# A change to a kernel

A Trainium2 kernel in Tile for eight cores. Each change is traced through the code before it is run; then its result is given, and at the end why.

## The inputs

From the reference program:

~~~python
D_MODEL = 1024
BATCH = 1
SEQ = 256
DEPTH = 2
ATT_HEADS = 8
ATT_KV_HEADS = 2
HEAD_DIM = 64
WINDOW = 128
ATT_BLOCK = 128
ATT_WIDTH = ATT_HEADS * HEAD_DIM
KV_WIDTH = ATT_KV_HEADS * HEAD_DIM
CONV_WIDTH = 512
CONV_K = 3
POOL_SIZES = (2, 4, 8, 16)
POOL_GROUP = 128
POOL_WIDTH = 512
SGU_GROUPS = 4
SGU_CHUNK = 128
SGU_WIDTH = 512
SGU_GROUP = SGU_WIDTH // SGU_GROUPS
N_BRANCH = 4
BRANCH_WIDTH = 512
IN_COLS = ATT_WIDTH + 2 * KV_WIDTH + 3 * CONV_WIDTH + POOL_WIDTH + 2 * SGU_WIDTH + N_BRANCH * D_MODEL
FFN_HIDDEN = 2816
N_EXPERTS = 8
TOP_K = 2
N_DENSE = (DEPTH + 1) // 2
N_MOE = DEPTH // 2
RMS_EPS = 1e-6
NEG_INF = -1e30
kernel_name = "hybrid_gated_multimixer_moe_trunk"
_drawn_inputs = setup_float32
def setup_float32(seed: int = 0) -> dict:
    key = jax.random.key(0)
    ks = jax.random.split(key, 24)
    nrm = lambda k, shape, scale: jax.random.normal(k, shape, jnp.float32) * scale
    gain = lambda k, shape: 1.0 + 0.05 * jax.random.normal(k, shape, jnp.float32)
    return {
        "x": nrm(ks[0], (BATCH, SEQ, D_MODEL), 1.0),
        "ln_mix_g": gain(ks[1], (DEPTH, D_MODEL)),
        "w_in": nrm(ks[2], (DEPTH, D_MODEL, IN_COLS), D_MODEL ** -0.5),
        "attn_sinks": nrm(ks[3], (DEPTH, ATT_HEADS), 1.0),
        "conv_w": nrm(ks[4], (DEPTH, CONV_K, CONV_WIDTH), CONV_K ** -0.5),
        "pool_w": nrm(ks[5], (DEPTH, len(POOL_SIZES), POOL_GROUP, POOL_GROUP), POOL_GROUP ** -0.5),
        "pool_scale": gain(ks[6], (DEPTH, POOL_WIDTH)),
        "sgu_w": nrm(ks[7], (DEPTH, SGU_GROUPS, SGU_CHUNK, SGU_CHUNK), SGU_CHUNK ** -0.5),
        "sgu_b": gain(ks[8], (DEPTH, SGU_GROUPS, SGU_CHUNK)),
        "w_branch": nrm(ks[9], (DEPTH, N_BRANCH, BRANCH_WIDTH, D_MODEL), BRANCH_WIDTH ** -0.5),
        "w_out": nrm(ks[10], (DEPTH, D_MODEL, D_MODEL), D_MODEL ** -0.5),
        "ln_ffn_g": gain(ks[11], (DEPTH, D_MODEL)),
        "dense_w_gate": nrm(ks[12], (N_DENSE, D_MODEL, FFN_HIDDEN), D_MODEL ** -0.5),
        "dense_w_up": nrm(ks[13], (N_DENSE, D_MODEL, FFN_HIDDEN), D_MODEL ** -0.5),
        "dense_w_down": nrm(ks[14], (N_DENSE, FFN_HIDDEN, D_MODEL), FFN_HIDDEN ** -0.5),
        "router_w": nrm(ks[15], (N_MOE, D_MODEL, N_EXPERTS), D_MODEL ** -0.5),
        "router_b": nrm(ks[16], (N_MOE, N_EXPERTS), 0.01),
        "moe_w_gate": nrm(ks[17], (N_MOE, N_EXPERTS, D_MODEL, FFN_HIDDEN), D_MODEL ** -0.5),
        "moe_w_up": nrm(ks[18], (N_MOE, N_EXPERTS, D_MODEL, FFN_HIDDEN), D_MODEL ** -0.5),
        "moe_w_down": nrm(ks[19], (N_MOE, N_EXPERTS, FFN_HIDDEN, D_MODEL), FFN_HIDDEN ** -0.5),
        "ln_final_g": gain(ks[20], (D_MODEL,)),
    }
def setup_float32(seed=0):
    import zlib
    import numpy as np
    out = dict(_drawn_inputs(seed))
    spreads = {}
    factors = {'attn_sinks': 2.871, 'router_b': 6.418}
    for name, (base, spread) in spreads.items():
        noise = np.random.default_rng([zlib.crc32(name.encode()), seed]).standard_normal(out[name].shape)
        drawn = base * np.exp(spread * noise) if base else spread * noise
        out[name] = __import__('jax').numpy.asarray(drawn.astype(out[name].dtype))
    for name, factor in factors.items():
        out[name] = (out[name] * factor).astype(out[name].dtype)
    return out
def setup_inputs():
    return {k: jnp.asarray(v).astype(jnp.bfloat16) for k, v in setup_float32(0).items()}
~~~

## The kernel

This version passes the check below. Parts that the changes do not touch are left out, as marked.

~~~python
import ml_dtypes
import numpy as np
import concourse.bass as bass
from concourse import mybir
F32 = mybir.dt.float32
BF = mybir.dt.bfloat16
ALU = mybir.AluOpType
ACTF = mybir.ActivationFunctionType
AX = mybir.AxisListType
D = 1024
S = 256
IN_COLS = 7936
COL_Q, COL_K, COL_V, COL_C, COL_P, COL_U, COL_SV, COL_G = 0, 512, 640, 768, 2304, 2816, 3328, 3840
# ... lines 14 to 20 stand in the diff
def input_shard_spec():
    return {
        "attn_sinks": (None, ALL),
        "conv_w": (None, None, ALL),
        "pool_w": (None, PAIR, None, "hbm"),
# ... lines 26 to 32 stand in the diff
        "dense_w_up": (None, None, ALL),
        "dense_w_down": (None, ALL, None),
        "moe_w_gate": (None, ALL, None, None),
        "moe_w_up": (None, ALL, None, None),
        "moe_w_down": (None, ALL, None, None),
    }
def _tables():
    p = np.arange(128)[:, None]
    f = np.arange(128)[None, :]
    ident = (p == f).astype(np.float32)
    neg = -1e30
    m_prev = np.where(f > p, 0.0, neg)
    m_cur = np.where(f <= p, 0.0, neg)
# ... lines 46 to 53 stand in the diff
    for w in (2, 4, 8, 16):
        cnt = np.minimum(t + 1, w)
# ... lines 56 to 62 stand in the diff
def kernel(tc, ins, outs):
    nc = tc.nc
    out = outs[0]
    pe, dve, act, pool_e, sp = nc.tensor, nc.vector, nc.scalar, nc.gpsimd, nc.sync
    pid = sp.partition_id()
    tab_np, bands_np, f32_np, sel_np = _tables()
    tab_d = nc.inline_tensor(tab_np, name="tab_c")
    bands_d = nc.inline_tensor(bands_np, name="bands_c")
    f32_d = nc.inline_tensor(f32_np, name="f32_c")
    sel_d = nc.inline_tensor(sel_np, name="sel_c")
# ... lines 73 to 75 left out
    with es:
        cst = es.enter_context(tc.sbuf_pool(name="cst", bufs=1))
        exch = es.enter_context(tc.sbuf_pool(name="exch", bufs=1))
        wts = es.enter_context(tc.sbuf_pool(name="wts", bufs=1))
        wk = es.enter_context(tc.sbuf_pool(name="wk", bufs=1))
        wk2 = es.enter_context(tc.sbuf_pool(name="wk2", bufs=2))
        ps = es.enter_context(tc.psum_pool(name="ps", bufs=1))
        cnt = [0]
        def T(pool, shape, dt=BF, name=None, tag=None, **kw):
            cnt[0] += 1
            nm = f"{name}_{cnt[0]}"
            return pool.tile(shape, dt, name=nm, tag=tag or nm, **kw)
        def mm(dt=F32, shape=None):
# ... lines 89 to 102 stand in the diff
        cc = es.enter_context(tc.collective(replica_groups=[list(range(8))],
                                            shared_outs=[r_br[:], r_mg[:], r_x[:], r_st[:], r_a2a[:]], sems=NSEM))
        nsem = [0]
        es.enter_context(tc.manual_schedule(engines={ET.PE, ET.DVE, ET.Activation, ET.Pool, ET.SP}))
        def send(dst, src, kind):
            sem = cc.sems[nsem[0]]
            nsem[0] += 1
            n = cc.remote_dma_broadcast_einops(dst, src, remote_sem=sem, **kind)
            return sem, n, dst
        def land(tok):
            cc.wait_inc(tok[0], tok[1], acquire=[tok[2]])
        SYNC = mybir.DependencyInfo(mybir.DependencyClass.Sync, mybir.DependencyReason.DATA)
        def load(out_, in_, gate=None):
            i = sp.dma_start(out=out_, in_=in_)
            if gate is not None:
                tc.add_manual_dep(i.ins, gate.ins.name, SYNC, reason="load order")
        def mul(out_, a, b):
            return dve.tensor_tensor(out=out_, in0=a, in1=b, op=ALU.mult)
        XT = 45056 + 19 * 4096
# ... lines 122 to 137 stand in the diff
            pass
        def mix_tiles():
# ... lines 140 to 147 stand in the diff
            src = ins["w_in"][l].rearrange("(k p) c -> p k c", p=128)
            def cols(dst, off, n):
                load(dst, src[:, :, bass.ds(off, n)], gate)
            cols(w.w1[:, :, 0:64], pid * 64 + COL_Q, 64)
            cols(w.w1[:, :, 128:192], (pid // 4) * 64 + COL_K, 64)
            cols(w.w1[:, :, 64:128], pid * 64 + COL_C, 64)
            cols(w.w1[:, :, 192:256], pid * 64 + (COL_C + 512), 64)
            cols(w.w2[:, :, 0:64], (pid // 4) * 64 + COL_V, 64)
            cols(w.w2[:, :, 64:192], (pid // 2) * 128 + COL_P, 128)
# ... lines 157 to 207 stand in the diff
        pool_e.memset(mhalf[:], -0.5)
        zpad = T(cst, [128, 258], name="zpad")
        pool_e.memset(zpad[:], 0.0)
        scrap = T(ps, [128, 512], F32, name="scrap", tag="scrap")
        def warm(n, after=None):
            for _ in range(n):
# ... lines 214 to 219 stand in the diff
            junk = T(wts, [128, D], name="junk", offset=XT + b * 2048)
            act.activation(junk[:], xin[:, b], ACTF.Square, accum_out=ssq[:, b:b + 1])
        for k in range(0, 8, 2):
            tp = mm(BF, [128, 1024])
            for kk in range(2):
                for b in range(2):
                    pe.transpose(tp[:, kk * 256 + b * 128:kk * 256 + b * 128 + 128],
                                 xin[:, b, (k + kk) * 128:(k + kk + 1) * 128], ident)
            for kk in range(2):
                if kk:
                    act.activation(x0g[:, k + kk], tp[:, kk * 256:kk * 256 + 256], ACTF.Copy,
                                   scale=gmixf[:, k + kk:k + kk + 1])
                else:
                    dve.tensor_scalar(out=x0g[:, k + kk], in0=tp[:, kk * 256:kk * 256 + 256],
                                      scalar1=gmixf[:, k + kk:k + kk + 1], scalar2=None, op0=ALU.mult)
        def make_rstd(ssq_ap, out_=None):
            r = out_ if out_ is not None else T(wk2, [128, 2], F32, name="rstd", tag="rstd")
# ... lines 237 to 248 left out
        def ssq_landed():
            s_ = T(wk2, [128, 2], F32, name="ssx", tag="ssx")
            dve.tensor_reduce(out=s_[:], in_=r_st[:].rearrange("p r b -> p b r"), axis=AX.X, op=ALU.add)
            return s_
        xres = T(cst, [128, 256], F32, name="xres")
        xresg = T(cst, [128, 256], F32, name="xresg")
        gowf = T(cst, [128, 4], F32, name="gowf")
        hgow = T(cst, [128, 4], F32, name="hgow")
        snkn = T(cst, [128, 2], F32, name="snkn")
        snkf = T(cst, [128, 2], F32, name="snkf")
        plsf = T(cst, [64, 2], F32, name="plsf")
        rbf = T(cst, [128, 8], F32, name="rbf")
        cvf = T(cst, [128, 2, 3], F32, name="cvf")
        diag = []
        wsT = []
        def layer_consts():
            dve.tensor_copy(snkf[:], snk[:])
# ... lines 266 to 302 stand in the diff
                for k in range(8):
                    pe.matmul(p[:, 0:256], lhsT=w.w1[:, k, i * 128:i * 128 + 128], rhs=xg[:, k, :],
                              start=(k == 0), stop=(k == 7))
                return p
            def vproj(b):
                p = mm()
                for k in range(8):
                    pe.matmul(p[:, 0:256], lhsT=xg[:, k, b * 128:b * 128 + 128], rhs=w.w2[:, k, :],
                              start=(k == 0), stop=(k == 7))
                return p
            if tok is None:
                rstd = make_rstd(ssq[:])
                rbc = make_rbc(rstd)
# ... lines 316 to 318 left out
            else:
                land(tok[0])
                land(tok[1])
                rstd = make_rstd(ssq_landed()[:])
                p1 = proj(0)
                p2 = proj(1)
                rbc = make_rbc(rstd)
            t1 = T(wk, [128, 256], name="t1", tag="t31")
# ... lines 327 to 333 stand in the diff
            sc = sm()
            pe.matmul(sc[:, 0:384], lhsT=ident, rhs=amask, start=True, stop=False)
            pe.matmul(sc[:, 0:128], lhsT=t1[0:64, 0:128], rhs=t2[0:64, 0:128], start=False, stop=False)
            pe.matmul(sc[:, 128:384], lhsT=t1[0:64, 128:256], rhs=t2[0:64, 0:256], start=False, stop=True)
            act.activation(vps[:, 0], pv0[:, 0:256], ACTF.Copy, scale=rstd[:, 0:1])
            mx = T(wk2, [128, 2], F32, name="mx", tag="mx")
            dve.reduce_max(out=mx[:, 0:1], in_=sc[:, 0:128], axis=AX.X)
            dve.reduce_max(out=mx[:, 1:2], in_=sc[:, 128:384], axis=AX.X)
            nm = T(wk2, [128, 2], F32, name="nm", tag="nm")
            dve.tensor_scalar(out=nm[:], in0=mx[:], scalar1=-0.125, scalar2=snkn[:, l:l + 1], op0=ALU.mult, op1=ALU.min)
            pr = T(wk, [128, 384], name="pr", tag="pr")
            sums = T(wk2, [128, 2], F32, name="sums", tag="sums")
            se = T(wk2, [128, 2], F32, name="se", tag="se")
            act.activation(pr[:, 0:128], sc[:, 0:128], ACTF.Exp, bias=nm[:, 0:1], scale=0.125, accum_out=sums[:, 0:1])
            act.activation(pr[:, 128:384], sc[:, 128:384], ACTF.Exp, bias=nm[:, 1:2], scale=0.125,
                           accum_out=sums[:, 1:2])
            act.activation(se[:], nm[:], ACTF.Exp, bias=snkf[:, l:l + 1], scale=1.0)
# ... lines 351 to 356 left out
            dve.tensor_scalar(out=prn[:, 0:128], in0=pr[:, 0:128], scalar1=sums[:, 0:1], scalar2=None, op0=ALU.mult)
            dve.tensor_scalar(out=prn[:, 128:384], in0=pr[:, 128:384], scalar1=sums[:, 1:2], scalar2=None,
                              op0=ALU.mult)
            act.activation(vps[:, 1], pv1[:, 0:256], ACTF.Copy, scale=rstd[:, 1:2])
            pool_e.tensor_tensor(out=zpad[64:128, 2:258], in0=t2[64:128], in1=t3[64:128], op=ALU.mult)
            pp = mm()
            pe.matmul(pp[:, 0:128], lhsT=vps[:, 0, 64:192], rhs=bands[:, 0:128], start=True, stop=True)
            pe.matmul(pp[:, 128:256], lhsT=vps[:, 0, 64:192], rhs=bands[:, 128:256], start=True, stop=False)
            tpp = sm(BF, [128, 1024])
            for i in range(3):
                pe.transpose(tpp[:, i * 128:i * 128 + 128], prn[:, i * 128:i * 128 + 128], ident)
            pT = T(wk, [128, 384], name="pT", tag="pT")
            act.copy(pT[:], tpp[:, 0:384])
            pe.matmul(pp[:, 128:256], lhsT=vps[:, 1, 64:192], rhs=bands[:, 256:384], start=False, stop=True)
            pl = T(wk, [128, 256], name="pl", tag="pl")
            dve.tensor_copy(pl[:], pp[:, 0:256])
            sg = mm()
# ... lines 374 to 380 stand in the diff
                pe.matmul(cp[64:128, 0:256], lhsT=diag[l][64:128, j], rhs=zpad[64:128, j:j + 256],
                          start=(j == 0), stop=(j == 2))
            o = sm()
            pe.matmul(o[0:64, 0:128], lhsT=vps[:, 0, 0:64], rhs=pT[:, 0:128], start=True, stop=True)
            pe.matmul(o[0:64, 128:256], lhsT=vps[:, 0, 0:64], rhs=pT[:, 128:256], start=True, stop=False)
# ... lines 386 to 436 stand in the diff
            return xs, tx, ts, gate
        wfg = T(wts, [128, 8, FH], name="wfg", offset=W_FFN)
        wfu = T(wts, [128, 8, FH], name="wfu", offset=W_FFN + 5632)
        wfd = T(wts, [128, 3, D], name="wfd", offset=W_FFN + 11264)
        def load_ffn_gu(gate):
            load(wfg[:], ins["dense_w_gate"][0].rearrange("(k p) c -> p k c", p=128), gate)
            load(wfu[:], ins["dense_w_up"][0].rearrange("(k p) c -> p k c", p=128), gate)
        def load_ffn_d(gate):
            load(wfd[:, 0:2], ins["dense_w_down"][0, 0:256].rearrange("(k p) c -> p k c", p=128), gate)
            load(wfd[0:96, 2], ins["dense_w_down"][0, 256:352], gate)
        ORDER = [6, 7, 8, 9, 10, 0, 1, 2, 3, 4, 5]
        wgu, wdn = {}, {}
        def load_gu(c, gate=None):
            pair = []
            for q, nm_ in enumerate(("moe_w_gate", "moe_w_up")):
                t = T(wts, [128, 8, 256], name="wgu", offset=WGU + (c * 2 + q) * 4096)
                load(t[:], ins[nm_][0, 0].rearrange("(k p) c -> p k c", p=128)[:, :, c * 256:c * 256 + 256], gate)
                pair.append(t)
            wgu[c] = pair
        def load_dn(c, gate=None):
            t = T(wts, [128, 2, D], name="wdn", offset=c * 4096)
            load(t[:], ins["moe_w_down"][0, 0, c * 256:c * 256 + 256].rearrange("(k p) c -> p k c", p=128), gate)
# ... lines 459 to 532 stand in the diff
            pe.transpose(tpx[:, b * 128:b * 128 + 128], xres[:, b * 128:b * 128 + 128], identf)
        dve.tensor_copy(xrt[:].rearrange("p b d -> p (b d)"), tpx[:, 0:256])
        land(tx)
        lgp = sm()
        for b in range(2):
            for k in range(8):
                pe.matmul(lgp[:, b * 8:b * 8 + 8], lhsT=r_x[:, k, b * 128:b * 128 + 128], rhs=rw[:, k],
                          start=(k == 0), stop=(k == 7))
# ... lines 541 to 550 stand in the diff
        ixf = T(wk, [128, 2, 2], F32, name="ixf")
        msk = T(wk, [128, 2, 8], name="msk")
        oh = T(wk, [128, 2, 8], F32, name="oh")
        cmb = T(wk, [128, 2, 8], F32, name="cmb")
        for b in range(2):
            dve.scalar_tensor_tensor(out=lg[:, b], in0=lgp[:, b * 8:b * 8 + 8], scalar=rstd[:, b:b + 1], in1=rbf[:],
                                     op0=ALU.mult, op1=ALU.add)
# ... lines 558 to 561 left out
        dve.tensor_copy(ixf[:], ix[:, :, 0:2])
        for b in range(2):
            dve.tensor_scalar(out=oh[:, b], in0=iota[:, 0:8], scalar1=ixf[:, b, 0:1], scalar2=None, op0=ALU.is_equal)
        for b in range(2):
            dve.scalar_tensor_tensor(out=msk[:, b], in0=iota[:, 0:8], scalar=ixf[:, b, 1:2], in1=oh[:, b],
                                     op0=ALU.is_equal, op1=ALU.add)
# ... lines 568 to 578 stand in the diff
            dve.scalar_tensor_tensor(out=posw[:, b], in0=pos[:, b * 8:b * 8 + 8], scalar=1.0, in1=sel[:], op0=ALU.mult,
                                     op1=ALU.mult, accum_out=po[:, b:b + 1])
        def gather_rows(c0, n):
            it = iotm[:, c0:c0 + n]
            pb = T(wk, [128, 2, n], name="pb", tag="pb")
            for b in range(2):
                dve.tensor_scalar(out=pb[:, b], in0=it, scalar1=po[:, b:b + 1], scalar2=None, op0=ALU.is_equal)
            hg = T(wk, [128, 8, n], name="hg", tag="hg")
            for k0 in (0, 4):
                q = mm()
                for k in range(4):
                    for b in range(2):
                        pe.matmul(q[:, k * n:k * n + n], lhsT=hn[:, b, k0 + k], rhs=pb[:, b], start=(b == 0),
                                  stop=(b == 1))
                if k0:
                    act.copy(hg[:, 4:8].rearrange("p k n -> p (k n)"), q[:, 0:4 * n])
# ... lines 595 to 598 left out
        def weights_of_combine():
# ... lines 600 to 607 left out
            act.activation(ew[:], dm[:], ACTF.Exp)
            w1t = T(wk, [128, 2], F32, name="w1t")
            dve.tensor_scalar(out=w1t[:], in0=ew[:], scalar1=2.0, scalar2=2.0, op0=ALU.mult, op1=ALU.add)
            dve.reciprocal(out=w1t[:], in_=w1t[:])
            mul(ew[:], ew[:], w1t[:])
            for b in range(2):
                dve.tensor_scalar(out=oh[:, b], in0=iota[:, 0:8], scalar1=ixf[:, b, 0:1], scalar2=w1t[:, b:b + 1],
                                  op0=ALU.is_equal, op1=ALU.mult)
                dve.tensor_scalar(out=cmb[:, b], in0=iota[:, 0:8], scalar1=ixf[:, b, 1:2], scalar2=ew[:, b:b + 1],
                                  op0=ALU.is_equal, op1=ALU.mult)
            dve.tensor_tensor(out=cmb[:], in0=cmb[:], in1=oh[:], op=ALU.add)
            return cmaxi
        def moe_pass(c0, n, ry, first):
            it = iotm[:, c0:c0 + n]
            hg = gather_rows(c0, n)
# ... lines 623 to 633 stand in the diff
                return pw
            def scatter_t(b, pw):
                tq = sm(BF, [128, 1024])
                for e in range(8):
                    pe.transpose(tq[0:n, e * 128:e * 128 + 128], pw[:, e, 0:n], ident)
                act.copy(pwT[0:n, b].rearrange("p e t -> p (e t)"), tq[0:n, :])
            pend = None
            nd = 0
            def down(hts, aa):
                nonlocal nd
                for i, (c, h) in enumerate(hts):
                    for y, o0 in ((y0, 0), (y1, 512)):
# ... lines 646 to 648 left out
            for gi, grp in enumerate(groups):
                hts = [(c, h) for c in grp for h in range(2)]
                pg, pu = mm(), mm()
# ... lines 652 to 673 left out
            ys = T(wk, [128, 8, 128], name="ys", tag="ys")
# ... lines 675 to 703 left out
        ts = send(r_st[:], fst[:], AG)
        tx = send(r_f, fs[:].rearrange("p b d -> p (b d)"), AG)
# ... lines 706 to 713 left out
~~~

## The check

Each version is built for the chip and then run in the instruction-level simulator with its race detector on. The run must end, and the outputs must be finite and agree with the reference within bounds. A version can fail by a data race, a semaphore race, a deadlock, NaN or inf, wrong values, a read of memory that it has not written, or a refusal by the build. The simulator fills memory that was never written with NaN and refuses most reads of bytes that still belong to an earlier tile. Tile gives a tile its slot at its first write; tiles of one tag take their slots in the order in which the code first writes them, while other ready work may be reordered; a deadlock over slots is found when the kernel is built.

## Change 1, to the kernel above

~~~diff
--- before.py
+++ after.py
@@ -14,7 +14,7 @@
 FH = 352
 EH = 2816
 NHT = 22
-CAP = 64
+CAP = 96
 EPS = 1e-6
 ALL = ("core_a", "core_b", "hbm")
 PAIR = ("core_a", "core_b")
@@ -26,7 +26,7 @@
         "pool_scale": (None, ALL),
         "sgu_w": (None, PAIR, None, None),
         "sgu_b": (None, PAIR, None),
-        "w_branch": (None, None, None, ALL),
+        "w_branch": (None, "hbm", None, PAIR),
         "w_out": (None, None, ALL),
         "ln_ffn_g": (None, ALL),
         "dense_w_gate": (None, None, ALL),
@@ -46,8 +46,7 @@
     amask = np.concatenate([m_cur, m_prev, m_cur], axis=1)
     upper = (p <= f).astype(np.float32)
     strict = (p < f).astype(np.float32)
-    ones = np.ones((128, 128), np.float32)
-    tab = np.concatenate([ident, amask, upper, strict, ones], axis=1)
+    tab = np.concatenate([ident, amask, upper, strict], axis=1)
     bands = []
     t = np.arange(256)[None, :]
     s = np.arange(256)[:, None]
@@ -56,7 +55,7 @@
         m = ((s <= t) & (s > t - w)) / cnt - (s == t)
         bands.append(np.concatenate([m[:128, :128], m[:128, 128:], m[128:, 128:]], axis=1))
     bands = np.concatenate(bands, axis=1)
-    f32 = np.concatenate([ident, ones, np.broadcast_to(np.arange(256)[None, :], (128, 256))], axis=1)
+    f32 = np.broadcast_to(np.arange(256)[None, :], (128, 256))
     sel = np.concatenate([np.broadcast_to(np.eye(8)[e][None, :], (128, 8)) for e in range(8)], axis=1)
     return (tab.astype(ml_dtypes.bfloat16), bands.astype(ml_dtypes.bfloat16),
             np.ascontiguousarray(f32, dtype=np.float32), np.ascontiguousarray(sel, dtype=np.float32))
@@ -89,14 +88,13 @@
             return T(ps, shape or [128, 512], dt, name="mm", tag="mm", bufs=4)
         def sm(dt=F32, shape=None):
             return T(ps, shape or [128, 512], dt, name="sm", tag="sm", bufs=2)
-        r_br = T(exch, [128, 8, 512], name="r_br")
-        r_mg = T(exch, [128, 8, 256], name="r_mg")
+        r_br = T(exch, [128, 8, 256], name="r_br")
+        r_mg = T(exch, [128, 2, 8, 256], name="r_mg")
         r_x = T(exch, [128, 8, 256], name="r_x")
         r_st = T(exch, [128, 8, 2], F32, name="r_st")
         r_a2a = T(exch, [128, 8, 256], name="r_a2a")
-        r_xt = r_a2a
-        r_y = r_mg[:].rearrange("p r f -> p (r f)")[:, 0:1024].rearrange("p (r f) -> p r f", r=8)
-        r_f = r_br[:].rearrange("p r f -> p (r f)")[:, 0:2048].rearrange("p (r f) -> p r f", r=8)
+        r_y = r_mg[:].rearrange("p i r f -> p (i r f)")[:, 0:1024].rearrange("p (r f) -> p r f", r=8)
+        r_f = r_br[:]
         AG = dict(repeat="R p f -> S p R f")
         A2A = dict(rearrange="R p S f -> S p R f")
         NSEM = 18
@@ -122,16 +120,17 @@
         xin = T(wts, [128, 2, D], name="xin", offset=XT + 4096)
         for b in range(2):
             load(xin[:, b], ins["x"][0, b * 128:b * 128 + 128])
-        tab = T(cst, [128, 896], name="tab")
-        ident, amask, upper, strict, ones = (tab[:, 0:128], tab[:, 128:512], tab[:, 512:640],
-                                             tab[:, 640:768], tab[:, 768:896])
+        tab = T(cst, [128, 768], name="tab")
+        ident, amask, upper, strict = tab[:, 0:128], tab[:, 128:512], tab[:, 512:640], tab[:, 640:768]
         act.dma_start(out=tab[:], in_=tab_d[:, :])
         gmix = T(cst, [128, 8], name="gmix")
         act.dma_start(out=gmix[:], in_=ins["ln_mix_g"][0].rearrange("(k p) -> p k", p=128),
                       allow_slow_non_contiguous=True)
-        tf = T(cst, [128, 512], F32, name="tf")
-        act.dma_start(out=tf[:], in_=f32_d[:, :])
-        identf, onesf, iota = tf[:, 0:128], tf[:, 128:256], tf[:, 256:512]
+        ones = T(cst, [128, 128], name="ones")
+        dve.memset(ones[:], 1.0)
+        onesf = T(cst, [128, 128], F32, name="onesf")
+        dve.memset(onesf[:], 1.0)
+        identf = T(cst, [128, 128], F32, name="identf")
         W_FFN = 24 * 1024 + 512
         WGU = 22 * 2048
         class MixW:
@@ -140,8 +139,8 @@
             w = MixW()
             w.w1 = T(wts, [128, 8, 384], name="w1", offset=0)
             w.w2 = T(wts, [128, 8, 256], name="w2", offset=6144)
-            w.w3 = T(wts, [128, 8, 4, 128], name="w3", offset=10240)
-            w.wb = T(wts, [128, 2, 8, 128], name="wb", offset=18432)
+            w.w3 = T(wts, [128, 8, 2, 256], name="w3", offset=10240)
+            w.wb = T(wts, [128, 8, 256], name="wb", offset=18432)
             w.wo = T(wts, [128, 8, 128], name="wo", offset=22528)
             return w
         def load_proj(w, l, gate=None):
@@ -157,51 +156,57 @@
             cols(w.w2[:, :, 192:256], pid * 64 + COL_SV, 64)
             cols(w.w1[:, :, 320:384], pid * 64 + (COL_C + 1024), 64)
             cols(w.w1[:, :, 256:320], pid * 64 + COL_U, 64)
-        def load_gates(w, l, gate=None):
+        def load_gates(w, l, j, gate=None):
             src = ins["w_in"][l].rearrange("(k p) c -> p k c", p=128)
-            for n in range(4):
-                load(w.w3[:, :, n, :], src[:, :, bass.ds(pid * 128 + (COL_G + n * 1024), 128)], gate)
+            load(w.w3[:, :, j, :],
+                 src[:, :, bass.ds((pid % 2) * 2048 + (pid // 2) * 256 + (COL_G + j * 1024), 256)], gate)
         def load_branch(w, l, gate=None):
-            for n in range(4):
-                load(w.wb[64 * (n % 2):64 * (n % 2) + 64, n // 2],
-                     ins["w_branch"][l, n].rearrange("(r p) c -> p r c", p=64), gate)
+            for j in range(2):
+                load(w.wb[64 * j:64 * j + 64], ins["w_branch"][l, j].rearrange("(r p) c -> p r c", p=64), gate)
         def load_out(w, l, gate=None):
             load(w.wo[:], ins["w_out"][l].rearrange("(k p) c -> p k c", p=128), gate)
         mw0 = mix_tiles()
         load_proj(mw0, 0)
-        load_gates(mw0, 0)
+        load_gates(mw0, 0, 0)
+        load_gates(mw0, 0, 1)
         load_branch(mw0, 0)
         load_out(mw0, 0)
-        apid = act.partition_id()
+        ppid = pool_e.partition_id()
+        snk = T(cst, [128, 2], name="snk")
+        pool_e.dma_start(out=snk[:], in_=ins["attn_sinks"].rearrange("l h -> h l").broadcast_to([128, 2]),
+                         allow_slow_non_contiguous=True)
+        convw = T(cst, [128, 2, 3], name="convw")
+        pool_e.dma_start(out=convw[64:128], in_=ins["conv_w"].rearrange("l j c -> c l j"),
+                         allow_slow_non_contiguous=True)
+        sgw = T(cst, [128, 2, 128], name="sgw")
+        pool_e.dma_start(out=sgw[:], in_=ins["sgu_w"].rearrange("l g t s -> t (l g) s"))
+        sgb = T(cst, [1, 2, 128], name="sgb")
+        pool_e.dma_start(out=sgb[:], in_=ins["sgu_b"].rearrange("l g t -> g l t"))
+        bands = T(cst, [128, 384], name="bands")
+        pool_e.dma_start(out=bands[:], in_=bands_d[:, bass.ds((ppid // 2) * 384, 384)])
+        plw = T(cst, [128, 2, 64], name="plw")
+        pool_e.dma_start(out=plw[:], in_=ins["pool_w"].rearrange("l g c d -> c (l g) d"))
+        pls = T(cst, [64, 2], name="pls")
+        pool_e.dma_start(out=pls[:], in_=ins["pool_scale"].rearrange("l c -> c l"), allow_slow_non_contiguous=True)
         xown = T(cst, [128, 2, 128], name="xown")
-        act.dma_start(out=xown[:], in_=ins["x"][0].rearrange("(b p) d -> p b d", p=128)[:, :, bass.ds(apid * 128, 128)])
-        bands = T(cst, [128, 384], name="bands")
-        act.dma_start(out=bands[:], in_=bands_d[:, bass.ds((apid // 2) * 384, 384)])
-        convw = T(cst, [128, 2, 3], name="convw")
-        act.dma_start(out=convw[64:128], in_=ins["conv_w"].rearrange("l j c -> c l j"), allow_slow_non_contiguous=True)
-        snk = T(cst, [128, 2], name="snk")
-        act.dma_start(out=snk[:], in_=ins["attn_sinks"].rearrange("l h -> h l").broadcast_to([128, 2]),
-                      allow_slow_non_contiguous=True)
-        sgw = T(cst, [128, 2, 128], name="sgw")
-        act.dma_start(out=sgw[:], in_=ins["sgu_w"].rearrange("l g t s -> t (l g) s"))
-        sgb = T(cst, [1, 2, 128], name="sgb")
-        act.dma_start(out=sgb[:], in_=ins["sgu_b"].rearrange("l g t -> g l t"))
-        plw = T(cst, [128, 2, 64], name="plw")
-        act.dma_start(out=plw[:], in_=ins["pool_w"].rearrange("l g c d -> c (l g) d"))
-        pls = T(cst, [64, 2], name="pls")
-        act.dma_start(out=pls[:], in_=ins["pool_scale"].rearrange("l c -> c l"), allow_slow_non_contiguous=True)
         gow = T(cst, [128, 4], name="gow")
-        act.dma_start(out=gow[:, 0:2], in_=ins["ln_ffn_g"].rearrange("l p -> p l"), allow_slow_non_contiguous=True)
-        act.dma_start(out=gow[:, 2:3], in_=ins["ln_mix_g"][1:2].rearrange("l p -> p l")[bass.ds(apid * 128, 128)],
-                      allow_slow_non_contiguous=True)
         sel = T(cst, [128, 8], F32, name="sel")
-        act.dma_start(out=sel[:], in_=sel_d[:, bass.ds(apid * 8, 8)])
         rw = T(cst, [128, 8, 8], name="rw")
-        act.dma_start(out=rw[:], in_=ins["router_w"][0].rearrange("(k p) e -> p k e", p=128))
         rb = T(cst, [128, 8], name="rb")
-        act.dma_start(out=rb[:], in_=ins["router_b"].broadcast_to([128, 8]))
         gfin = T(cst, [128, 128], name="gfin")
-        act.dma_start(out=gfin[:], in_=ins["ln_final_g"][None, :][:, bass.ds(apid * 128, 128)].broadcast_to([128, 128]))
+        iota = T(cst, [128, 256], F32, name="iota")
+        def late_params(gate):
+            load(xown[:], ins["x"][0].rearrange("(b p) d -> p b d", p=128)[:, :, bass.ds(pid * 128, 128)], gate)
+            sp.dma_start(out=gow[:, 0:2], in_=ins["ln_ffn_g"].rearrange("l p -> p l"), allow_slow_non_contiguous=True)
+            sp.dma_start(out=gow[:, 2:3], in_=ins["ln_mix_g"][1:2].rearrange("l p -> p l")[bass.ds(pid * 128, 128)],
+                         allow_slow_non_contiguous=True)
+        def router_params(gate):
+            load(sel[:], sel_d[:, bass.ds(pid * 8, 8)], gate)
+            load(rw[:], ins["router_w"][0].rearrange("(k p) e -> p k e", p=128), gate)
+            load(rb[:], ins["router_b"].broadcast_to([128, 8]), gate)
+            load(gfin[:], ins["ln_final_g"][None, :][:, bass.ds(pid * 128, 128)].broadcast_to([128, 128]), gate)
+            load(iota[:], f32_d[:, :], gate)
+        late_params(None)
         negid = T(cst, [128, 128], name="negid")
         iotm = T(cst, [128, 256], F32, name="iotm")
         mhalf = T(cst, [128, 2], F32, name="mhalf")
@@ -214,6 +219,7 @@
                 pe.matmul(scrap[:], lhsT=ident, rhs=tab[:, 128:640], start=True, stop=True)
         gmixf = T(cst, [128, 8], F32, name="gmixf")
         dve.tensor_copy(gmixf[:], gmix[:])
+        dve.tensor_copy(identf[:], ident)
         ssq = T(cst, [128, 2], F32, name="ssq")
         x0g = T(wts, [128, 8, 256], name="x0g", offset=XT + 8192)
         for b in range(2):
@@ -266,37 +272,39 @@
             dve.tensor_scalar(out=snkn[:], in0=snk[:], scalar1=-1.0, scalar2=None, op0=ALU.mult)
             dve.tensor_copy(cvf[64:128], convw[64:128])
             dve.tensor_copy(plsf[:], pls[:])
-            dve.tensor_copy(gowf[:, 0:3], gow[:, 0:3])
-            dve.tensor_scalar(out=hgow[:, 0:3], in0=gow[:, 0:3], scalar1=0.5, scalar2=None, op0=ALU.mult)
-            dve.tensor_copy(rbf[:], rb[:])
+            tp_ = sm(BF, [128, 1024])
+            for l in range(2):
+                pe.transpose(tp_[:, l * 128:128 + l * 128], sgw[:, l], ident)
+            for l in range(2):
+                w = T(cst, [128, 128], name="wsT")
+                mul(w[:], tp_[:, l * 128:128 + l * 128], upper)
+                wsT.append(w)
+                dg = T(cst, [128, 3, 64], name="cdiag")
+                for j in range(3):
+                    pool_e.tensor_scalar(out=dg[64:128, j], in0=tab[64:128, 64:128], scalar1=cvf[64:128, l, j:j + 1],
+                                         scalar2=None, op0=ALU.mult)
+                diag.append(dg)
+        def residual_consts():
             tp_ = sm(BF, [128, 1024])
             for b in range(2):
                 pe.transpose(tp_[:, b * 128:b * 128 + 128], xown[:, b], ident)
-            for l in range(2):
-                pe.transpose(tp_[:, 256 + l * 128:384 + l * 128], sgw[:, l], ident)
+            dve.tensor_copy(gowf[:, 0:3], gow[:, 0:3])
+            dve.tensor_scalar(out=hgow[:, 0:3], in0=gow[:, 0:3], scalar1=0.5, scalar2=None, op0=ALU.mult)
             dve.tensor_copy(xres[:], tp_[:, 0:256])
             dve.tensor_scalar(out=xresg[:], in0=xres[:], scalar1=gowf[:, 0:1], scalar2=None, op0=ALU.mult)
-            for l in range(2):
-                w = T(cst, [128, 128], name="wsT")
-                mul(w[:], tp_[:, 256 + l * 128:384 + l * 128], upper)
-                wsT.append(w)
-                dg = T(cst, [128, 3, 64], name="cdiag")
-                for j in range(3):
-                    dve.tensor_scalar(out=dg[64:128, j], in0=tab[64:128, 64:128], scalar1=cvf[64:128, l, j:j + 1],
-                                      scalar2=None, op0=ALU.mult)
-                diag.append(dg)
         def router_consts():
+            dve.tensor_copy(rbf[:], rb[:])
             dve.tensor_scalar(out=negid[:], in0=ident, scalar1=-1024.0, scalar2=None, op0=ALU.mult)
-            dve.tensor_scalar(out=iotm[:], in0=iota, scalar1=-1024.0, scalar2=None, op0=ALU.add)
+            dve.tensor_scalar(out=iotm[:], in0=iota[:], scalar1=-1024.0, scalar2=None, op0=ALU.add)
         def send_stats(sqsrc):
             sq = T(wk, [128, 256], name="sq", tag="sq")
             act.activation(sq[:], sqsrc, ACTF.Square)
             p = sm()
             for b in range(2):
-                pe.matmul(p[:, b:b + 1], lhsT=sq[:, b * 128:b * 128 + 128], rhs=tab[:, 768:769], start=True, stop=True)
+                pe.matmul(p[:, b:b + 1], lhsT=sq[:, b * 128:b * 128 + 128], rhs=ones[:, 0:1], start=True, stop=True)
             st = T(wk, [128, 2], F32, name="st", tag="st")
-            dve.tensor_copy(st[:], p[:, 0:2])
-            return send(r_st[:], st[:], AG)
+            gate = dve.tensor_copy(st[:], p[:, 0:2])
+            return send(r_st[:], st[:], AG), gate
         def mixer(l, xg, tok, w, first_consts, loads):
             def proj(i):
                 p = mm()
@@ -327,7 +335,20 @@
             t2 = T(wk, [128, 256], name="t2", tag="t32")
             t3 = T(wk, [128, 256], name="t3", tag="t33")
             vps = T(wk, [128, 2, 256], name="vps", tag="vps")
-            ybr = T(wk, [128, 2, 256], name="ybr", tag="ybr")
+            ybr = T(wk, [128, 4, 2, 256], name="ybr", tag="ybr")
+            th = T(wk, [128, 2, 2, 256], name="th", tag="ys")
+            gall = T(wk, [128, 2, 2, 256], F32, name="gall", tag="hn")
+            mall = T(wk, [128, 2, 2, 256], F32, name="mall", tag="pwT")
+            def gates(j):
+                p = mm()
+                for i in range(2):
+                    for k in range(8):
+                        pe.matmul(p[:, i * 256:i * 256 + 256], lhsT=w.w3[:, k, j, i * 128:i * 128 + 128],
+                                  rhs=xg[:, k, :], start=(k == 0), stop=(k == 7))
+                g = gall[:, j]
+                for i in range(2):
+                    mul(g[:, i], p[:, i * 256:i * 256 + 256], rbc[:])
+                act.activation(th[:, j], g, ACTF.Tanh, scale=0.5)
             mul(t1[:], p1[:, 0:256], rbc[:])
             mul(t2[:], p2[:, 0:256], rbc[:])
             pv0 = vproj(0)
@@ -374,7 +395,7 @@
             for b in range(2):
                 pe.matmul(sg[0:64, b * 128:b * 128 + 128], lhsT=vps[:, b, 192:256], rhs=wsT[l][:], start=True,
                           stop=False)
-                pe.matmul(sg[0:64, b * 128:b * 128 + 128], lhsT=tab[0:1, 768:832], rhs=sgb[0:1, l], start=False,
+                pe.matmul(sg[0:64, b * 128:b * 128 + 128], lhsT=ones[0:1, 0:64], rhs=sgb[0:1, l], start=False,
                           stop=True)
             cp = mm()
             for j in range(3):
@@ -386,51 +407,51 @@
             pe.matmul(o[0:64, 128:256], lhsT=vps[:, 1, 0:64], rhs=pT[:, 256:384], start=False, stop=True)
             pq = mm()
             pe.matmul(pq[0:64, 0:256], lhsT=plw[:, l], rhs=pl[:], start=True, stop=True)
-            mul(ybr[64:128, 1], sg[0:64, 0:256], t3[0:64])
-            mul(ybr[64:128, 0], cp[64:128, 0:256], t1[64:128])
-            last = act.copy(ybr[0:64, 0], o[0:64, 0:256])
-            act.activation(ybr[0:64, 1], pq[0:64, 0:256], ACTF.Copy, scale=plsf[:, l:l + 1])
-            tb = send(r_br[:], ybr[:].rearrange("p n t -> p (n t)"), AG)
+            mul(ybr[64:128, 0, 1], sg[0:64, 0:256], t3[0:64])
+            mul(ybr[64:128, 0, 0], cp[64:128, 0:256], t1[64:128])
+            act.activation(ybr[0:64, 0, 1], pq[0:64, 0:256], ACTF.Copy, scale=plsf[:, l:l + 1])
+            last = act.copy(ybr[0:64, 0, 0], o[0:64, 0:256])
+            dve.tensor_copy(ybr[64:128, 1:4].rearrange("p s n t -> p s (n t)"),
+                            ybr[64:128, 0:1].rearrange("p s n t -> p s (n t)").broadcast_to([64, 3, 512]))
+            dve.tensor_copy(ybr[0:64, 1:4].rearrange("p s n t -> p s (n t)"),
+                            ybr[0:64, 0:1].rearrange("p s n t -> p s (n t)").broadcast_to([64, 3, 512]))
+            tm = []
+            tb = send(r_br[:], ybr[:].rearrange("p s n t -> p (s n) t"), A2A)
             loads[0](last)
-            th = T(wk, [128, 4, 256], name="th", tag="th")
-            for n in range(4):
-                p = mm()
-                for k in range(8):
-                    pe.matmul(p[:, 0:256], lhsT=w.w3[:, k, n], rhs=xg[:, k, :], start=(k == 0), stop=(k == 7))
-                g = T(wk2, [128, 256], name="g", tag="g")
-                mul(g[:], p[:, 0:256], rbc[:])
-                act.activation(th[:, n], g[:], ACTF.Tanh, scale=0.5)
+            for j in range(2):
+                gates(j)
+            if tok is None:
+                residual_consts()
             land(tb)
-            ups = [mm() for _ in range(4)]
-            for h in range(2):
+            for i in range(2):
+                ups = mm()
                 for r in range(8):
-                    for n in (2 * h, 2 * h + 1):
-                        lo = 64 * (n % 2)
-                        pe.matmul(ups[n][:, 0:256], lhsT=w.wb[lo:lo + 64, h, r],
-                                  rhs=r_br[lo:lo + 64, r, h * 256:h * 256 + 256],
-                                  start=(r == 0), stop=(r == 7))
-            ms = T(wk, [128, 4, 256], F32, name="ms", tag="pwT")
-            for n in range(4):
-                dve.scalar_tensor_tensor(out=ms[:, n], in0=th[:, n], scalar=1.0, in1=ups[n][:, 0:256], op0=ALU.add,
-                                         op1=ALU.mult)
-                if n in (1, 2):
-                    dve.tensor_tensor(out=ms[:, n], in0=ms[:, n - 1], in1=ms[:, n], op=ALU.add)
-            mg = T(wk, [128, 256], name="mg", tag="mg")
-            last = dve.tensor_tensor(out=mg[:], in0=ms[:, 2], in1=ms[:, 3], op=ALU.add)
-            tm = send(r_mg[:], mg[:], AG)
+                    for j in range(2):
+                        pe.matmul(ups[:, j * 256:j * 256 + 256],
+                                  lhsT=w.wb[64 * j:64 * j + 64, r, i * 128:i * 128 + 128],
+                                  rhs=r_br[64 * j:64 * j + 64, r], start=(r == 0), stop=(r == 7))
+                ms = mall[:, i]
+                dve.scalar_tensor_tensor(out=ms, in0=th[:, :, i], scalar=1.0,
+                                         in1=ups[:].rearrange("p (j t) -> p j t", j=2), op0=ALU.add, op1=ALU.mult)
+                mg = T(wk2, [128, 256], name="mg", tag="mg")
+                last = dve.tensor_tensor(out=mg[:], in0=ms[:, 0], in1=ms[:, 1], op=ALU.add)
+                tm.append(send(r_mg[:, i], mg[:], AG))
+            warm(5)
             loads[1](last)
-            land(tm)
             p = mm()
-            for r in range(8):
-                pe.matmul(p[:, 0:256], lhsT=w.wo[:, r], rhs=r_mg[:, r], start=(r == 0), stop=(r == 7))
+            for i in range(2):
+                land(tm[i])
+                for r in range(8):
+                    pe.matmul(p[:, 0:256], lhsT=w.wo[:, 2 * (r // 2) + i], rhs=r_mg[:, i, r],
+                              start=(i == 0 and r == 0), stop=(i == 1 and r == 7))
             return p
         def new_x(src, gcol, nextg):
             xs = T(wk, [128, 256], name="xs", tag="xs")
-            gate = dve.scalar_tensor_tensor(out=xs[:], in0=src, scalar=hgow[:, gcol:gcol + 1], in1=xresg[:],
+            dve.scalar_tensor_tensor(out=xs[:], in0=src, scalar=hgow[:, gcol:gcol + 1], in1=xresg[:],
                                             op0=ALU.mult, op1=ALU.add)
             tx = send(r_x[:], xs[:], AG)
             dve.scalar_tensor_tensor(out=xres[:], in0=src, scalar=0.5, in1=xres[:], op0=ALU.mult, op1=ALU.add)
-            ts = send_stats(xres[:])
+            ts, gate = send_stats(xres[:])
             if nextg is not None:
                 dve.tensor_scalar(out=xresg[:], in0=xres[:], scalar1=gowf[:, nextg:nextg + 1], scalar2=None,
                                   op0=ALU.mult)
@@ -459,74 +480,77 @@
             wdn[c] = t
         p = mixer(0, x0g, None, mw0, True, (load_ffn_gu, load_ffn_d))
         xs, tx, ts, gate = new_x(p[:, 0:256], 0, 2)
-        router_consts()
         mw1 = mix_tiles()
         load_proj(mw1, 1, gate)
-        load_gates(mw1, 1, gate)
+        router_params(gate)
         land(tx)
         land(ts)
         rstd = make_rstd(ssq_landed()[:])
         act_t = []
         rbc = None
+        dacc = [T(ps, [128, 512], F32, name="dacc", tag="y0"), scrap, None, None]
+        def ffn_down(h):
+            n = 128 if h < 2 else 96
+            for j in range(8):
+                pe.matmul(dacc[j // 2][:, (j % 2) * 256:(j % 2) * 256 + 256],
+                          lhsT=wfd[0:n, h, j * 128:j * 128 + 128], rhs=act_t[h][0:n], start=(h == 0), stop=(h == 2))
         for h in range(3):
             n = 128 if h < 2 else 96
-            pg, pu = mm(), mm()
-            for k in range(8):
-                pe.matmul(pg[0:n, 0:256], lhsT=wfg[:, k, h * 128:h * 128 + n], rhs=r_x[:, k], start=(k == 0),
-                          stop=(k == 7))
-            for k in range(8):
-                pe.matmul(pu[0:n, 0:256], lhsT=wfu[:, k, h * 128:h * 128 + n], rhs=r_x[:, k], start=(k == 0),
-                          stop=(k == 7))
+            pgu = mm()
+            pg, pu = pgu[0:n, 0:256], pgu[0:n, 256:512]
+            for dst, wf in ((pg, wfg), (pu, wfu)):
+                for k in range(8):
+                    pe.matmul(dst, lhsT=wf[:, k, h * 128:h * 128 + n], rhs=r_x[:, k], start=(k == 0), stop=(k == 7))
             if rbc is None:
                 rbc = make_rbc(rstd)
             gs = T(wk2, [128, 256], F32, name="gs", tag="gs")
-            mul(gs[0:n], pg[0:n, 0:256], rbc[0:n])
+            mul(gs[0:n], pg, rbc[0:n])
             tt = T(wk2, [128, 256], F32, name="tt", tag="mt")
             act.activation(tt[0:n], gs[0:n], ACTF.Tanh, scale=0.5)
+            us = T(wk2, [128, 256], F32, name="us", tag="g")
+            mul(us[0:n], pu, rbc[0:n])
             dve.scalar_tensor_tensor(out=tt[0:n], in0=tt[0:n], scalar=1.0, in1=gs[0:n], op0=ALU.add, op1=ALU.mult)
             a = T(wk, [128, 256], name="a", tag=f"act{h}")
-            mul(a[0:n], tt[0:n], pu[0:n, 0:256])
+            mul(a[0:n], tt[0:n], us[0:n])
             act_t.append(a)
+        dacc[2:4] = [sm(), sm()]
+        for h in range(3):
+            ffn_down(h)
         snd = T(wts, [128, 8, 256], name="snd", offset=XT + 4096)
-        for j in range(8):
-            p = mm()
-            for h in range(3):
-                n = 128 if h < 2 else 96
-                pe.matmul(p[:, 0:256], lhsT=wfd[0:n, h, j * 128:j * 128 + 128], rhs=act_t[h][0:n], start=(h == 0),
-                          stop=(h == 2))
+        for j in range(4):
+            d_ = snd[:, 2 * j:2 * j + 2].rearrange("p j t -> p (j t)")
             if j % 2:
-                gate = act.copy(snd[:, j], p[:, 0:256])
+                gate = act.copy(d_, dacc[j][:])
             else:
-                dve.tensor_copy(snd[:, j], p[:, 0:256])
+                dve.tensor_copy(d_, dacc[j][:])
         ta = send(r_a2a[:], snd[:], A2A)
-        load_branch(mw1, 1, gate)
+        warm(5)
+        load_gates(mw1, 1, 0, gate)
         land(ta)
         p = mm()
         for r in range(8):
             pe.matmul(p[:, 0:256], lhsT=ident, rhs=r_a2a[:, r], start=(r == 0), stop=(r == 7))
-        yt = T(wk2, [128, 256], F32, name="yt", tag="gs")
-        mul(yt[:], p[:, 0:256], rbc[:])
-        xs, tx, ts, gate = new_x(yt[:], 2, 1)
+        warm(5)
+        xs, tx, ts, gate = new_x(p[:, 0:256], 2, 1)
+        load_gates(mw1, 1, 1, gate)
+        load_branch(mw1, 1, gate)
         load_out(mw1, 1, gate)
         load_gu(ORDER[0], gate)
         load_gu(ORDER[1], gate)
+        router_consts()
         def after_br(g):
+            load_gu(ORDER[2], g)
             load_dn(ORDER[0], g)
+        def after_mg(g):
             load_dn(ORDER[1], g)
-        def after_mg(g):
-            load_gu(ORDER[2], g)
         p = mixer(1, r_x, (tx, ts), mw1, False, (after_br, after_mg))
         xs, tx, ts, gate = new_x(p[:, 0:256], 1, None)
         for i in range(3, 11):
             load_gu(ORDER[i], gate)
-            load_dn(ORDER[i - 1], gate)
+            if i < 10:
+                load_dn(ORDER[i - 1], gate)
+        load_dn(ORDER[9], gate)
         load_dn(ORDER[10], gate)
-        tp_ = sm(BF, [128, 1024])
-        for b in range(2):
-            pe.transpose(tp_[:, b * 128:b * 128 + 128], xs[:, b * 128:b * 128 + 128], ident)
-        xt = T(wk, [128, 256], name="xt", tag="xt")
-        dve.tensor_copy(xt[:], tp_[:, 0:256])
-        tt_ = send(r_xt[:], xt[:], AG)
         xrt = T(wk, [128, 2, 128], F32, name="xrt")
         tpx = sm()
         for b in range(2):
@@ -541,10 +565,12 @@
         land(ts)
         rstd = T(wk, [128, 2], F32, name="rstdm")
         make_rstd(ssq_landed()[:], rstd)
-        land(tt_)
         hn = T(wk, [128, 2, 8, 128], name="hn")
         for b in range(2):
-            act.activation(hn[:, b], r_xt[:, :, b * 128:b * 128 + 128], ACTF.Copy, scale=rstd[:, b:b + 1])
+            tp_ = mm(BF, [128, 1024])
+            for k in range(8):
+                pe.transpose(tp_[:, k * 128:k * 128 + 128], r_x[:, k, b * 128:b * 128 + 128], ident)
+            act.activation(hn[:, b].rearrange("p k d -> p (k d)"), tp_[:], ACTF.Copy, scale=rstd[:, b:b + 1])
         lg = T(wk, [128, 2, 8], F32, name="lg")
         m8 = T(wk, [128, 2, 8], F32, name="m8")
         ix = T(wk, [128, 2, 8], mybir.dt.uint32, name="ix")
@@ -568,11 +594,11 @@
         pos = sm()
         pe.matmul(pos[:, 0:8], lhsT=negid[:], rhs=msk[:, 0], start=True, stop=False)
         pe.matmul(pos[:, 0:8], lhsT=strict, rhs=msk[:, 0], start=False, stop=True)
-        pe.matmul(pos[:, 8:16], lhsT=ones, rhs=msk[:, 0], start=True, stop=False)
+        pe.matmul(pos[:, 8:16], lhsT=ones[:], rhs=msk[:, 0], start=True, stop=False)
         pe.matmul(pos[:, 8:16], lhsT=negid[:], rhs=msk[:, 1], start=False, stop=False)
         pe.matmul(pos[:, 8:16], lhsT=strict, rhs=msk[:, 1], start=False, stop=True)
-        pe.matmul(pos[:, 16:24], lhsT=ones, rhs=msk[:, 0], start=True, stop=False)
-        pe.matmul(pos[:, 16:24], lhsT=ones, rhs=msk[:, 1], start=False, stop=True)
+        pe.matmul(pos[:, 16:24], lhsT=ones[:], rhs=msk[:, 0], start=True, stop=False)
+        pe.matmul(pos[:, 16:24], lhsT=ones[:], rhs=msk[:, 1], start=False, stop=True)
         posw = T(wk, [128, 2, 8], F32, name="posw")
         po = T(wk, [128, 2], F32, name="po")
         for b in range(2):
@@ -623,11 +649,12 @@
             y0 = T(ps, [128, 512], F32, name="y0", tag="y0")
             y1 = scrap if first else T(ps, [128, 512], F32, name="y1", tag="scrap")
             pwT = T(wk, [128, 2, 8, 128], name="pwT", tag="pwT")
+            pws = T(wk, [128, 2, 8, CAP], name="pws", tag="ybr")
             groups = [ORDER[i:i + 2] for i in range(0, 11, 2)]
             side = []
             cnt_ = None
             def scatter_weights(b):
-                pw = T(wk2, [128, 8, CAP], name="pw", tag="pw")
+                pw = pws[:, b]
                 for e in range(8):
                     dve.tensor_scalar(out=pw[:, e, 0:n], in0=it, scalar1=posm[:, b, e:e + 1],
                                       scalar2=cmb[:, b, e:e + 1], op0=ALU.is_equal, op1=ALU.mult)
~~~

### Trace

1. Hunks in the diff's order.
 - `CAP` goes from 64 to 96. It reaches `gather_rows`, `pws` and the MoE passes.
 - `w_branch` is sharded `(None, "hbm", None, PAIR)`, two branches by 256 columns per core.
 - The tables lose `ones`, `identf` and `onesf`, which are now made on chip. `iota` is its own load.
 - `r_br` is [128, 8, 256], `r_mg` is [128, 2, 8, 256], `r_xt` is gone, and `r_y` and `r_f` are re-viewed.
 - `w3` is [128, 8, 2, 256] and `wb` is [128, 8, 256]. `load_gates` takes `j`, and `load_branch` has two loads.
 - Small loads move from the Activation queue to Pool and SP, with `late_params` and `router_params`.
 - `layer_consts` is split, and `send_stats` returns a gate.
 - Mixer: `ybr` has four copies sent by A2A, `gates(j)` puts two groups in one `mm` bank, `ups` is one bank per `i`, and there are two `r_mg` sends.
 - FFN: `pgu` shares a bank, and `dacc` is four banks for eight outputs (tags `y0`, `scrap`, two `sm`).
 - MoE: `hn` comes from transposes of `r_x`, and `pws` uses tag `ybr`.

2. Does the re-sharding agree with the sends? The send is `ybr[:].rearrange("p s n t -> p (s n) t")` under A2A, so slot S = 2s + n goes to core S. Core 5 gets s=2, n=1. Its gate load reads from `(5 % 2) * 2048 + (5 // 2) * 256`, which is branches 2 and 3, columns 512 to 767. `pool_w` is sharded group by PAIR and paired with `ppid // 2`, so hbm is the remaining bit, and `w_branch[l, j]` holds the same two branches. Partitions 0-63 of `n=1` are pooling and 64-127 are the spatial gate, as branches 2 and 3 were. Closes.

3. Is the output projection indexed correctly? Half `i` from core r covers block 2*(r//2)+i, and the weight is `w.wo[:, 2 * (r // 2) + i]`. For r=5, i=1 that is block 5, columns 640-767, and (5//2)*256+128 = 640. Cores 4 and 5 add the two branch pairs. The accumulator `p` has one start (i=0, r=0) and one stop. Closes.

4. Do `wts` offsets still fit? `w3` is 8*2*256*2 = 8192 bytes, 10240 to 18432. `wb` is 4096 bytes to 22528, and `wo` ends at 24576, below `W_FFN` = 25088. `snd` is 4096 bytes between XT+4096 and XT+8192. Closes.

5. Is the semaphore count kept? Printed sends before: two mixers of 2, three `new_x` of 2, `ta`, `tt_`, and two final sends, which make 14. Now: 6 + 6 + 1 + 2 = 15. `NSEM` is 18, which leaves three for the MoE passes. 256 tokens take 4 passes at 64 and 3 at 96, which would give 18 both times, but the pass loop is left out. No fault is shown.

6. PSUM slots: `mm` 4, `sm` 2, `scrap` 1 and `y0` 1 make eight banks. `dacc[2:4] = [sm(), sm()]` takes both `sm` slots after the h loop, and no further `sm()` is requested before the copies to `snd` free them. Closes.

7. `gates(j)`: two column groups in one bank, but k is the inner loop. For i=0, eight matmuls finish, then i=1 starts and clears the bank's written-bits. The data of columns 0-255 stays and nobody adds to it again. `pgu` has the same order: `dst` outside, k inside. The layer-constant transposes overwrite and never add. All safe.

8. `ups` has the opposite nesting. Quoted: `for r in range(8):` outside, `for j in range(2):` inside, output `ups[:, j * 256:j * 256 + 256]`, flag `start=(r == 0)`. The tile is [128, 512] fp32 = 2048 bytes, exactly one bank, and both outputs cover 128 partitions, so all four quadrants. Does the second start disturb the first group?
 - r=0, j=0: start, bits cleared over the bank, columns 0-255 written with product 0, bits set.
 - r=0, j=1: start again. The Trainium skill's PSUM page states that a first matmul clears the bits of the whole 2 KiB bank on each quadrant written, not only its own columns. Bits of columns 0-255 become clear, and columns 256-511 are written and set.
 - r=1, j=0: no start, bits clear, so it overwrites. Product 0 is lost.
 - r=1, j=1: bits set, so it adds correctly.
 - r=4: both add. r=7: j=0 holds products 1 to 7, j=1 holds 0 to 7.
 So branch 2*hbm loses source core 0 entirely, one eighth of its contraction, for both `i`, on every core and in both layers. The earlier version gave each branch its own bank (`ups = [mm() for _ in range(4)]`), so its interleaving was harmless.

9. A second question on the same lines: `lhsT=w.wb[64 * j:64 * j + 64, ...]` uses row tiles 0 and 64 in turn, into one bank. The skill's PSUM page warns that different row tiles must not write one bank at once, and queue order between TensorE instructions does not cover that. That is a possible bank conflict on the chip. Whether the simulator's detector models it is not shown by the code, so it ranks as possible.

10. `ffn_down`: `for j in range(8)` inside each h, output `dacc[j // 2]` half `j % 2`, `start=(h == 0)`.
 - h=0: j=0 starts bank 0, then j=1 starts the same bank and clears the bits of columns 0-255.
 - h=1, j=0: bits clear, so it overwrites the h=0 product. j=1 adds.
 - h=2: both add.
 Every even j (0, 2, 4, 6) loses 128 of this core's 352 hidden rows. Correction to step 6: slot safety there holds, but the contents of `dacc` are wrong. The damage goes through `snd` into the sum over cores, and dropping 128 of 352 rows on each core is far outside rounding.

11. Do these errors produce NaN first? The lost products are replaced by finite overwrites, and every column read is written. Division and exponent inputs stay finite. No NaN follows.

12. Remaining places.
 - `us` carries `rbc`, so removing `yt` is consistent.
 - `hn` transposes `r_x[:, k, ...]`, which `land(tx)` ordered earlier, into a [128, 1024] bf16 bank. Fine.
 - `pws` is 3072 bytes in a slot of 4096. Fine.
 - `q[:, 0:4 * n]` is 384 columns. Fine.
 - The broadcast copies of `ybr` read slot 0, which both halves have written, and run on DVE in SBUF. Fine.
 - `pool_e.tensor_scalar` for `diag` reads SBUF only. Fine.
 - `identf` is now handed to `pe.transpose` as a whole tile without `[:]`. The printed code does not show whether the builder takes it, so nothing rests on it.
 - `residual_consts` writes `xresg` and `hgow` before the first `new_x`. Fine.

13. Weighing. The lost accumulation in `ups` is certain on every schedule, since TensorE runs matmuls in program order, and it is met first, in layer 0. `ffn_down` repeats it. The row-tile conflict is only possible. The forecast is that the kernel builds and ends with finite values that miss the reference.

Verdict before the run: it gives wrong values (chance of passing: 7 in 100).

### Result

The version failed with a data race.

~~~text
concourse.bass_interp.WorkerRaceCondition: Worker process crashed during simulation: 1 (exit code 1), 2 (exit code 1), 3 (exit code 1), 4 (exit code 1), 6 (exit code 1), 7 (exit code 1), 8 (exit code 1)
Worker 1 raised bass_rust.PsumBankConflict: PSUM bank conflict (core 0): PE WRITE(mm_98_431) and the earlier PE WRITE(mm_98_431) both use PSUM bank 1, partitions 0-31, and nothing orders them: the earlier instruction is PE instruction #228 and engine PE is only synchronized with PE instructions through #158. PSUM collision: two Tensor Engine matmuls from different row tiles (stationary operands at SBUF partitions 0 and 64, tiling mode 64x128) write the same PSUM bank quadrant (partitions 0-127 and 0-127) without ordering. The PE array runs different row tiles of one tiling mode concurrently; o [cut]
Prior Instruction I-432 :  PE Matmult wait:S[DVE_88]>=30 out=[dt.float32@mm_98_431_set:[[512, 128], [1, 256]]] in=[dt.bfloat16@r_br_1_114_set:[[2048, 64], [1, 256]], dt.bfloat16@wb_15_139_set:[[2048, 64], [1, 128]]] start_tensor_calc=True stop_tensor_calc=False tile_size=(64, 128) tile_position=(0, 0) ldweights=False  layer=timed_kernel
Current Instruction I-433 :  PE Matmult out=[dt.float32@mm_98_431_set+256:[[512, 128], [1, 256]]] in=[dt.bfloat16@r_br_1_114_set+131072:[[2048, 64], [1, 256]], dt.bfloat16@wb_15_139_set+131072:[[2048, 64], [1, 128]]] start_tensor_calc=True stop_tensor_calc=False tile_size=(64, 128) tile_position=(64, 0) ldweights=False  layer=timed_kernel
Prior Instruction Traceback:
File "kernel.py", line 481, in kernel
p = mixer(0, x0g, None, mw0, True, (load_ffn_gu, load_ffn_d))
File "kernel.py", line 430, in mixer
pe.matmul(ups[:, j * 256:j * 256 + 256],
~~~

## Trying a fix

Steps 8 and 9 of the trace found this. I-432 and I-433 are the r=0 products for j=0 and j=1 into `mm_98_431`, from row tiles 0 and 64, in one bank. Each branch needs its own bank, which also keeps its sum; `ffn_down`, step 10, needs closed groups.

~~~diff
--- before.py
+++ after.py
@@ -425,13 +425,14 @@
             land(tb)
             for i in range(2):
-                ups = mm()
+                ups = [mm(), mm()]
                 for r in range(8):
                     for j in range(2):
-                        pe.matmul(ups[:, j * 256:j * 256 + 256],
+                        pe.matmul(ups[j][:, 0:256],
                                   lhsT=w.wb[64 * j:64 * j + 64, r, i * 128:i * 128 + 128],
                                   rhs=r_br[64 * j:64 * j + 64, r], start=(r == 0), stop=(r == 7))
                 ms = mall[:, i]
-                dve.scalar_tensor_tensor(out=ms, in0=th[:, :, i], scalar=1.0,
-                                         in1=ups[:].rearrange("p (j t) -> p j t", j=2), op0=ALU.add, op1=ALU.mult)
+                for j in range(2):
+                    dve.scalar_tensor_tensor(out=ms[:, j], in0=th[:, j, i], scalar=1.0, in1=ups[j][:, 0:256],
+                                             op0=ALU.add, op1=ALU.mult)
                 mg = T(wk2, [128, 256], name="mg", tag="mg")
                 last = dve.tensor_tensor(out=mg[:], in0=ms[:, 0], in1=ms[:, 1], op=ALU.add)
@@ -490,7 +491,7 @@
         rbc = None
         dacc = [T(ps, [128, 512], F32, name="dacc", tag="y0"), scrap, None, None]
-        def ffn_down(h):
-            n = 128 if h < 2 else 96
-            for j in range(8):
+        def ffn_down(j):
+            for h in range(3):
+                n = 128 if h < 2 else 96
                 pe.matmul(dacc[j // 2][:, (j % 2) * 256:(j % 2) * 256 + 256],
                           lhsT=wfd[0:n, h, j * 128:j * 128 + 128], rhs=act_t[h][0:n], start=(h == 0), stop=(h == 2))
@@ -515,6 +516,6 @@
             act_t.append(a)
         dacc[2:4] = [sm(), sm()]
-        for h in range(3):
-            ffn_down(h)
+        for j in range(8):
+            ffn_down(j)
         snd = T(wts, [128, 8, 256], name="snd", offset=XT + 4096)
         for j in range(4):
~~~

The two row tiles now write different banks, with one start and one stop in each. Two halves use all four `mm` slots, and the output tile can take the first slot after its DVE read. In `ffn_down` each output finishes its three products before the next start, so a cleared bit costs nothing. The remaining risk is a later fault that the early stop hid: an exchange order, or the semaphore count in left-out MoE lines. Chance of passing: 77 in 100.

The patched version passed the check.

The run confirms that the patched version as a whole passes; it was not run on a chip. The patch cures the fault. No run tested the `ffn_down` hunk alone, so its need rests on step 10. "Steps 8 and 9 of the trace found this" is too wide: the row tiles are step 9's, and step 8 found a different defect. The patch gives up the shared `ups` bank and the single DVE combine per half.

## Why change 1 failed

Different row tiles of one tiling mode run concurrently in the PE array, and two of them that write one bank quadrant unordered collide. The Trainium skill's PSUM page and the message both state this; TensorE queue order does not supply the order. Before the change each branch had its own bank.

A second rule decides steps 8 and 10: a `start` clears the written-bits of the whole bank on the quadrants it writes, so a group still open there loses its earlier products. No run showed that loss.

A chip would be harmed by the unpatched lines: the skill page reports error 1004 for different row tiles in one bank quadrant at four or more fp32 columns per matmul, and these write 256. This kernel on a chip: not run.

The trace in hindsight. Step 9 reached the exact lines and the right rule, then let it go as "a possible bank conflict" whose modelling "is not shown by the code". The check runs with a race detector on and lists a data race among the failures. Both operands and the shared bank were printed, so the pair was as certain as step 8's loss and sits in the same first two matmuls. Step 13 therefore ranked wrongly: the detector stops at the second matmul.

Steps 8 and 10 are sound by that second rule, but this run stopped before either could show. The patched version has neither loss. In step 5 the pass counts rest on left-out code; its 14 and 15 sends recount correctly from the printed lines.

To carry over. When outputs that had separate PSUM banks are merged into one, check the start partitions of the stationary operands as well as the `start` flags: 64-row operands at partitions 0 and 64 are different row tiles, and TensorE queue order does not keep their writes to one bank apart.
